# A change to a kernel

A Trainium2 kernel in raw Bass. Each change is traced through the code before it is run; then its result is given, and at the end why.

## The inputs

From the reference program:

~~~python
D_MODEL = 1024
BATCH = 1
SEQ = 512
DEPTH = 2
DEC_BATCH = 8
DEC_SEQ = 1
PAST_LEN = 1024
PAGE_SIZE = 128
N_MIXERS = 2
N_GLA_LAYERS = (DEPTH + 1) // 2
N_NSA_LAYERS = DEPTH // 2
D_FF = 4 * D_MODEL
EPS = 1e-6
GLA_HEADS = 4
GLA_DK_TOT = D_MODEL // 2
GLA_DV_TOT = D_MODEL
GLA_DK = GLA_DK_TOT // GLA_HEADS
GLA_DV = GLA_DV_TOT // GLA_HEADS
GLA_GATE_RANK = 16
GLA_TAU = 16.0
GLA_CHUNK = 64
GLA_IN = 2 * GLA_DK_TOT + 2 * GLA_DV_TOT + GLA_GATE_RANK
NSA_HEADS = 16
NSA_KV_HEADS = 4
NSA_GROUP = NSA_HEADS // NSA_KV_HEADS
HEAD_DIM = D_MODEL // NSA_HEADS
NSA_QD = NSA_HEADS * HEAD_DIM
NSA_KVD = NSA_KV_HEADS * HEAD_DIM
NSA_IN = NSA_QD + 6 * NSA_KVD + 3 * NSA_HEADS
L_CMP = 32
CMP_STRIDE = 16
CMP_HIDDEN = 4 * HEAD_DIM
L_SLC = 64
SLC_RATIO = L_SLC // CMP_STRIDE
N_SEL = 16
WINDOW = 512
NSA_QBLOCK = 64
ROT_DIM = HEAD_DIM // 4
ROPE_THETA = 500000.0
kernel_name = 'gla_nsa_hybrid_step'
~~~

The reference program's inputs, by name, type and shape:

~~~text
x_prompt: float32 [1, 512, 1024]
x_sample: float32 [8, 1, 1024]
state_gla: float32 [1, 8, 4, 128, 256]
cache_k_cmp: float32 [1, 80, 128, 4, 64]
cache_v_cmp: float32 [1, 80, 128, 4, 64]
cache_k_slc: float32 [1, 80, 128, 4, 64]
cache_v_slc: float32 [1, 80, 128, 4, 64]
cache_k_win: float32 [1, 8, 512, 4, 64]
cache_v_win: float32 [1, 8, 512, 4, 64]
page_table: int32 [8, 8]
norm_mix: float32 [2, 1024]
norm_mlp: float32 [2, 1024]
mlp_up: float32 [2, 1024, 4096]
mlp_down: float32 [2, 4096, 1024]
gla_w_in: float32 [1, 1024, 3088]
gla_w_gate2: float32 [1, 16, 512]
gla_b_gate: float32 [1, 512]
gla_g_out: float32 [1, 256]
gla_w_out: float32 [1, 1024, 1024]
nsa_w_in: float32 [1, 1024, 2608]
nsa_b_gate: float32 [1, 48]
nsa_g_q: float32 [1, 64]
nsa_g_k: float32 [1, 3, 64]
nsa_g_kcmp: float32 [1, 64]
nsa_cmp_pe: float32 [1, 2, 32, 64]
nsa_cmp_w1: float32 [1, 2, 32, 64, 256]
nsa_cmp_b1: float32 [1, 2, 256]
nsa_cmp_w2: float32 [1, 2, 256, 64]
nsa_w_out: float32 [1, 1024, 1024]
~~~

## The kernel

This version passes the check below. Parts that the changes do not touch are left out, as marked.

~~~python
import numpy as np
import concourse.bass as bass
from concourse import mybir
from contextlib import ExitStack
F32 = mybir.dt.float32
F32R = mybir.dt.float32r
BF16 = mybir.dt.bfloat16
I32 = mybir.dt.int32
ALU = mybir.AluOpType
ACT = mybir.ActivationFunctionType
AX = mybir.AxisListType
D = 1024
NP = 512
NS = 8
T = NP + NS
HT = T // 2
DC = D // 128
# ... lines 18 to 24 left out
RANK = 16
# ... lines 26 to 47 left out
PANELS = 4
# ... lines 49 to 68 left out
def trunk(nc, ins, outs):
    ctx = ExitStack()
    with ctx:
# ... lines 72 to 100 left out
        identb = carve("identb", 64).bitcast(BF16)
        zerosb = carve("zerosb", 256).bitcast(BF16)
# ... lines 103 to 145 left out
        gh_part = [part("gh_high", at["go"][0], DC, T), part("gh_rest", at["hT"][0], DC, T)]
# ... lines 147 to 149 left out
        wgr_part = [part("wgr_high", at["cum"][0], DC, RANK), part("wgr_rest", at["wgr"][0], DC, RANK)]
# ... lines 151 to 238 left out
        slot = [ctx.enter_context(nc.psum_tensor(f"slot{s}", [128, 2, 512], F32)) for s in range(4)]
        OUT_BANK, CMP_BANK = 4, 5
        slot += [slot[3][:, 0:1, :], slot[3][:, 1:2, :]]
        def sem(name):
            return ctx.enter_context(nc.semaphore(name))
        full = [sem(f"full{s}") for s in range(4)] + [sem("full_out_bank"), sem("full_cmp_bank")]
        free = [sem(f"free{s}") for s in range(4)] + [sem("free_out_bank"), sem("free_cmp_bank")]
# ... lines 246 to 260 left out
        mixed_rest_ready = [sem("mixed_first_rest_ready"), sem("mixed_second_rest_ready")]
# ... lines 262 to 374 left out
        product(("ms", 0), 2)
# ... lines 376 to 397 left out
        def mlp_products(layer):
            product(("ms", 2 * layer + 1), 2)
# ... lines 400 to 416 left out
        product(("ms", 2), 2)
# ... lines 418 to 494 left out
        for n in range(DC):
            product(("nout", n), 2 + n % 2)
# ... lines 497 to 499 left out
        def where(name, i=None, n=0):
            if i is None:
                return turn[name]
            slots, base, per = turn[name]
            s = n % len(slots)
            return slots[s], i * per + (base[s] + n // len(slots))
        def claim(eng, name, i=None, n=0):
            s, k = where(name, i, n)
            if not isinstance(k, int) or k > 0:
                eng.wait_ge(free[s], k)
            return slot[s], full[s]
        def await_product(eng, name, i=None, n=0):
            s, k = where(name, i, n)
            eng.wait_ge(full[s], k + 1)
            return slot[s], free[s]
# ... lines 515 to 539 left out
        def _(sp):
# ... lines 541 to 609 left out
            for n in (UNITS - 1, UNITS - 2):
                sp.wait_ge(full[n % 2], where(("s", n))[1] + 1)
# ... lines 612 to 625 left out
        def _(pool):
# ... lines 627 to 632 left out
            nc.gpsimd.memset(cols("zerosb", 0, 256), 0.0).then_inc(bf_ready, 1)
# ... lines 634 to 649 left out
            nc.gpsimd.tensor_tensor(wgr_part[1][:, :, :], wgr, wgr_part[0][:, :, :].bitcast(F32), ALU.subtract)\
                .then_inc(wgr_rest_ready, 1)
            gla_weights_rest(0)
            for c in range(DC // 2):
                pool.wait_ge(mixed_high_ready, c + 1)
                nc.gpsimd.tensor_tensor(gh_part[1][:, c, :], hT[:, c, :], gh_part[0][:, c, :].bitcast(F32),
                                        ALU.subtract).then_inc(mixed_rest_ready[0], 1)
# ... lines 657 to 718 left out
            for c in range(DC // 2):
                pool.wait_ge(mixed_high_ready, DC + c + 1)
                nc.gpsimd.tensor_tensor(u_part[1][:, c, :], hT[:, c, :], u_part[0][:, c, :].bitcast(F32),
                                        ALU.subtract).then_inc(mixed_rest_ready[0], 1)
            for what, n in steps():
                if what == "z" and n + 2 <= len(chunks):
                    projection_rest(n + 2)
                    if n == 6:
                        pool.wait_ge(mixed_rest_ready[0], DC)
                        pool.wait_ge(mixed_rest_ready[1], DC)
                        pool.wait_ge(rows_known, 1)
                        rows_load(0)
                elif what == "sw":
                    pool.wait_ge(full[where(("sw", n))[0]], where(("sw", n))[1] + 1)
                    nc.gpsimd.tensor_tensor(z4[:, n % 4, :], z4[:, n % 4, :], C("cos"), ALU.mult).then_inc(cos_ready, 1)
                elif what == "gt":
                    pool.wait_ge(full[where(("gt", 0))[0]], where(("gt", 0))[1] + 1)
            for r in range(10):
# ... lines 737 to 739 left out
                for sp in range(8):
                    if r or sp > 1:
                        r0, sp0 = (r, sp - 2) if sp > 1 else (r - 1, sp + 6)
                        pool.wait_ge(full[2 + sp % 2], where(("xt2", r0, sp0))[1] + 1)
                    if (r, sp) == (0, 2):
                        pool.wait_ge(roped, turned[len(chunks)])
                        pool.wait_ge(full[where(("gates", 0))[0]], where(("gates", 0))[1] + 1)
# ... lines 747 to 777 left out
            for m in range(8):
                if m == 0:
                    pool.wait_ge(full[1], where(("s", UNITS - 1))[1] + 1)
                    pool.wait_ge(full[0], where(("s", UNITS - 2))[1] + 1)
# ... lines 782 to 816 left out
        def _(act):
# ... lines 818 to 838 left out
            nc.scalar.activation(wgr_part[0][:, :, :], wgr, ACT.Copy).then_inc(wgr_high_ready, 1)
# ... lines 840 to 846 left out
            root(rstd, ("ms", 0))
            for n in range(1, 4):
                gla_weights_high(n)
            for c in range(DC):
                act.wait_ge(h_ready, c + 1)
                nc.scalar.activation(gh_part[0][:, c, :], hT[:, c, :], ACT.Copy).then_inc(mixed_high_ready, 1)
# ... lines 853 to 880 left out
            def exps_query(h):
# ... lines 882 to 884 left out
                if h >= 2:
                    act.wait_ge(full[1], where(("o", h - 2))[1] + 1)
# ... lines 887 to 924 left out
            for what, h in GLA_STEPS:
                if what == "kt":
                    ps, fr = await_product(act, ("kt", h))
                    if h >= 2:
                        act.wait_ge(full[0], where(("u", h - 2))[1] + 1)
# ... lines 930 to 969 left out
            od = slot[3][:, 1, 0:DC * NS].rearrange("p (b c) -> p c b", b=NS)
# ... lines 971 to 1051 left out
            root(rstd, ("ms", 2))
# ... lines 1053 to 1087 left out
            for what, r, sp in compression_steps():
                kv, g = r // 5, r % 5
                rows_turned = (8 if g < 4 else 2) * HH
                if what == "x":
                    if g == 0:
                        if sp == 0:
                            act.wait_ge(w1_in, 16 * (kv + 1))
                            if kv == 0:
                                act.wait_ge(full[0], where(("gt", 0))[1] + 1)
# ... lines 1097 to 1104 left out
                elif what == "g":
                    ps, fr = await_product(act, ("hid", r))
                    act.wait_ge(bias_ready, kv + 1)
                    if r:
                        act.wait_ge(full[3], where(("c", r - 1))[1] + 1)
# ... lines 1110 to 1145 left out
            for what, n in exps_behind():
# ... lines 1147 to 1161 left out
                elif what == "s":
# ... lines 1163 to 1167 left out
                    if n >= PST:
                        act.wait_ge(full[2], where(("t", n - PST))[1] + 1)
# ... lines 1170 to 1236 left out
            for n in range(4):
                if n == 2:
                    act.wait_ge(full[where("d_o")[0]], where("d_o")[1] + 1)
# ... lines 1240 to 1244 left out
        def _(dve):
# ... lines 1246 to 1268 left out
            def add_squares(n, c):
                dve.wait_ge(sq_ready, DC * n + c + 1)
                if c == 0:
                    if n:
                        dve.wait_ge(full[2], where(("ms", n - 1))[1] + 1)
# ... lines 1274 to 1278 left out
            nc.vector.tensor_copy(identb, C("ident")).then_inc(bf_ready, 1)
# ... lines 1280 to 1290 left out
            for c in range(DC // 2, DC):
                dve.wait_ge(mixed_high_ready, c + 1)
                nc.vector.tensor_tensor(gh_part[1][:, c, :], hT[:, c, :], gh_part[0][:, c, :].bitcast(F32),
                                        ALU.subtract).then_inc(mixed_rest_ready[1], 1)
# ... lines 1295 to 1300 left out
            def decay_exponents(h):
# ... lines 1302 to 1304 left out
                if h >= 2:
                    dve.wait_ge(full[3], where(("at", h - 2))[1] + 1)
                    dve.wait_ge(full[2], where(("kt", h - 2))[1] + 1)
# ... lines 1308 to 1329 left out
            def causal(h):
                ps, fr = await_product(dve, ("at", h))
                if h >= 2:
                    dve.wait_ge(full[1], where(("o", h - 2))[1] + 1)
# ... lines 1334 to 1428 left out
            def feed_forward(layer, before):
                ps, fr = await_product(dve, ("ms", 2 * layer + 1))
# ... lines 1431 to 1462 left out
            for c in range(DC // 2, DC):
                dve.wait_ge(mixed_high_ready, DC + c + 1)
                nc.vector.tensor_tensor(u_part[1][:, c, :], hT[:, c, :], u_part[0][:, c, :].bitcast(F32),
                                        ALU.subtract).then_inc(mixed_rest_ready[1], 1)
# ... lines 1467 to 1512 left out
            for x in xt_part:
                for s in range(2):
                    link(nc.vector.tensor_copy(x[:, s, 512:514], cols("zerosb", 0, 2)))
            link(nc.vector.memset(kcz, 0.0))
            for what, r, sp in compression_steps():
# ... lines 1518 to 1549 left out
                elif what == "ht":
                    hidden = slot[where(("hid", r))[0]]
                    dve.wait_ge(full_mm, 8 * r + 8)
                    if r == 9:
                        dve.wait_ge(full[0], where(("hid", 4))[1] + 1)
# ... lines 1555 to 1588 left out
            for what, n in attention_steps():
                if what == "prep":
# ... lines 1591 to 1594 left out
                    elif n >= 2:
                        dve.wait_ge(full[1], where(("s", 8 * n - 9))[1] + 1)
                        dve.wait_ge(full[0], where(("s", 8 * n - 10))[1] + 1)
# ... lines 1598 to 1613 left out
                elif what == "cs":
# ... lines 1615 to 1620 left out
                    if n:
                        dve.wait_ge(full[CMP_BANK], where(("ct", n - 1))[1] + 1)
# ... lines 1623 to 1678 left out
            win = slot[where("d_win")[0]]
# ... lines 1680 to 1683 left out
            one_over_sum(0, 0)
            link(nc.vector.tensor_scalar(scm, scm, tiny[:, 12:13], None, ALU.mult))
            dve.sem_inc(imp_ready, 1)
            link(nc.vector.memset(pad, 0.0))
            ps, fr = await_product(dve, "imp")
            link(nc.vector.tensor_copy(pad[:, 1:NB + 1], ps[:, 0, 0:NB]))
            dve.sem_inc(fr, 1)
            link(nc.vector.tensor_tensor(pair, pad[:, 1:4 * NBLK + 1], pad[:, 0:4 * NBLK], ALU.add))
            link(nc.vector.tensor_reduce(pslc, pair.rearrange("p (s n) -> p s n", n=4), AX.X, ALU.add))
            free_blocks = pslc[:, 1:NBLK - 2]
            link(nc.vector.tensor_reduce(tiny[:, 9:10], free_blocks, AX.X, ALU.min))
            link(nc.vector.scalar_tensor_tensor(eq, free_blocks, tiny[:, 9:10], C("rank"), ALU.is_equal, ALU.mult))
            link(nc.vector.tensor_reduce(tiny[:, 10:11], eq, AX.X, ALU.max))
            link(nc.vector.tensor_scalar(drop, eq, tiny[:, 10:11], NEG, ALU.is_equal, ALU.mult))
            link(nc.vector.memset(maskrow, 0.0))
            link(nc.vector.tensor_copy(maskrow[:, 4:HH - 4].rearrange("p (s n) -> p s n", n=4),
                                       drop.unsqueeze(2).to_broadcast([128, NBLK - 3, 4])))
            dve.wait_ge(gs_in, 16)
            link(nc.vector.tensor_scalar(scm, scm, gs[:, 0:1], None, ALU.mult))
            ps, fr = await_product(dve, "d_slc")
            link(nc.vector.tensor_tensor(ssl[:, 0:1024].rearrange("p (s n) -> p s n", n=HH),
                                         ps.rearrange("p a (s n) -> p (a s) n", n=HH),
                                         maskrow.unsqueeze(1).to_broadcast([128, CS, HH]), ALU.add))
            dve.sem_inc(fr, 1)
            neg_maximum(2, ssl, 1025)
            probabilities(1, 2, ssl, 1024)
            dve.sem_inc(slc_ready, 1)
            ps, fr = await_product(dve, "d_win")
            link(nc.vector.tensor_copy(swn[:, 0:512], ps[:, 0, :]))
            dve.sem_inc(fr, 1)
            neg_maximum(1, swn, 513)
            probabilities(2, 1, swn, 512)
            dve.sem_inc(dp_ready, 1)
            dve.wait_ge(prob_zero, 1)
            for m in range(0, 4, 2):
                ps, fr = await_product(dve, ("d_pt", m))
                for ins_ in own_keys(nc.vector.tensor_copy, m, ps):
                    last = ins_
                last.then_inc(dpt_ready, 1)
                dve.wait_ge(dpt_ready, m // 2 + 1)
                dve.sem_inc(fr, 1)
            for c in range(DC):
                dve.wait_ge(heads_high_ready, GH + 1 + c + 1)
                nc.vector.tensor_tensor(no_part[1][:, c, 0:NP], no[:, c, 0:NP], no_part[0][:, c, 0:NP].bitcast(F32),
                                        ALU.subtract).then_inc(no_rest_ready, 1)
            ps, fr = await_product(dve, "d_o")
            nc.vector.tensor_copy(o_rows.rearrange("p (a n) -> p a n", a=2), ps[:, :, :]).then_inc(o_rows_ready, 1)
            dve.wait_ge(o_rows_ready, 1)
            dve.sem_inc(fr, 1)
            ps, fr = await_product(dve, "d_ot")
            turned_o = ps[:, 0, 0:256].rearrange("q (g p o h) -> q g p o h", g=4, p=2, o=2)
            for p in range(2):
                for e in range(2):
                    r = slice(64 * e, 64 * e + 64)
                    last = nc.vector.tensor_copy(
                        no[r, 4 * p:4 * p + 4, NP:T].rearrange("q h (g o) -> q h g o", o=2),
                        turned_o[r, :, p, :, 8 * p + 4 * e:8 * p + 4 * e + 4].rearrange("q g o h -> q h g o"))
            last.then_inc(nod_ready, 1)
            dve.wait_ge(nod_ready, 1)
            dve.sem_inc(fr, 1)
            dve.wait_ge(heads_high_ready, GH + 1 + DC + 1)
            nc.vector.tensor_tensor(no_part[1][:, :, NP:T], no[:, :, NP:T], no_part[0][:, :, NP:T].bitcast(F32),
                                    ALU.subtract).then_inc(no_rest_ready, 1)
            add_to_x("nout", X_FF0, 1)
            feed_forward(1, X_NSA)
            for c in range(DC):
                ps, fr = await_product(dve, ("yt", c))
                nc.vector.tensor_copy(yout[:, :, 128 * c:128 * c + 128],
                                      ps[:, 0, :].rearrange("p (t n) -> p t n", t=TT)).then_inc(y_ready, 1)
                nc.vector.tensor_copy(youts[:, 128 * c:128 * c + 128], ps[0:NS, 1, 0:128]).then_inc(y_ready, 1)
                dve.wait_ge(y_ready, 2 * c + 2)
                dve.sem_inc(fr, 1)
        @block.tensor
        def _(pe):
            mm = nc.tensor.matmul
            ident = C("ident")
            def dense(ps, weights, moving, chunks, wait=None):
                for k in range(chunks):
                    if wait is not None:
                        wait(k)
                    for a in range(2):
                        last = mm(ps[0:weights(k).shape[1], a, 0:HT], weights(k), moving(k)[:, HT * a:HT * a + HT],
                                  start=k == 0, stop=k == chunks - 1)
                return last
            def mean_square(n):
                pe.wait_ge(sum_ready, DC * (n + 1))
                ps, fu = claim(pe, ("ms", n))
                dense(ps, lambda k: C("mean_d"), lambda k: sq_sum, 1).then_inc(fu, 1)
            pe.wait_ge(ident_in, 32)
            for c in range(DC):
                if c % (DC // 2) == 0:
                    pe.wait_ge(x_in[c // (DC // 2)], 16)
                ps, fu = claim(pe, ("xt", c))
                for t in range(TT):
                    nc.tensor.transpose(ps[:, 0, 128 * t:128 * t + 128], xin[:, t, 128 * c:128 * c + 128], ident)
                nc.tensor.transpose(ps[:, 1, 0:NS], xins[:, 128 * c:128 * c + 128], ident[0:NS, 0:NS])\
# ... lines 1780 to 1785 stand in the diff
                    if wait is not None:
                        wait(k)
                    for w, m in ((high, x_high), (high, x_rest), (rest, x_high)):
                        for a in range(2):
                            last = mm(ps[0:w.shape[2], a, 0:HT], w[:, k, :], m[:, k, HT * a:HT * a + HT],
                                      start=k == 0 and w is high and m is x_high, stop=k == DC - 1 and w is rest)
# ... lines 1792 to 1798 stand in the diff
                    pe.wait_ge(gw_rest_ready, first_block + n + 1)
                    ps, fu = claim(pe, (name, n))
                    split_products(ps, (high, gw_rest2[:, t % 2, :, columns]), gh_part).then_inc(fu, 1)
                    if n % 4 == 3:
                        pe.wait_ge(fu, where((name, n))[1] + 1)
                        pe.sem_inc(tile_used[t % 2], 1)
            gla_products("gq", 0, GH)
            pe.wait_ge(grank_ready, 1)
            for h in range(GH):
                ps, fu = claim(pe, ("gate", h))
                dense(ps, lambda k: gw2[:, DK * h:DK * h + DK], lambda k: grank, 1).then_inc(fu, 1)
            gla_products("gk", GH, GH)
            for n in range(20):
                t, q = n % 5, n // 5
                if t == 0:
                    pe.wait_ge(gw_rest_ready, 2 * GH + 2 * q + 2)
                rows = 128 if t < TT else NS
                ps, fu = claim(pe, ("gv", n))
                for k in range(DC):
                    high, rest = gw_high2[:, q % 2, k, :], gw_rest2[:, q // 2, k, 256 * (q % 2):256 * (q % 2) + 256]
                    for hp, w in ((0, high), (0, rest), (1, high)):
                        last = mm(ps[0:rows, 0, 0:256], gh_part[hp][:, k, 128 * t:128 * t + rows], w,
                                  start=k == 0 and w is high and hp == 0, stop=k == DC - 1 and hp == 1)
                last.then_inc(fu, 1)
                if n % 10 == 9:
                    pe.wait_ge(fu, where(("gv", n))[1] + 1)
                    pe.sem_inc(tile_used[q // 2], 1)
            gla_products("gr", 4 * 4, DC)
            pe.wait_ge(bf_ready, 3)
            pe.wait_ge(gv_ready, 20)
            def decode_out(b):
                for h in range(GH):
                    pe.wait_ge(s0_new, GH * b + h + 1)
                    for v in range(2):
                        n = DC * b + 2 * h + v
                        last = mm(slot[3][:, 1, n:n + 1], s0[:, b, h, 128 * v:128 * v + 128], gq[:, h, NP + b:NP + b + 1],
                                  start=True, stop=True)
                if b % 4 == 3:
                    last.then_inc(od_full, 1)
            for what, h in GLA_STEPS:
                if what == "kt":
                    pe.wait_ge(gdec_ready, h + 1)
                    ps, fu = claim(pe, ("kt", h))
                    for c in range(TT):
                        last = nc.tensor.transpose(ps[:, 0, 128 * c:128 * c + 128], kd2[:, h % 2, 128 * c:128 * c + 128], ident)
                    last.then_inc(fu, 1)
                elif what == "at":
                    pe.wait_ge(kp_ready, h + 1)
                    ps, fu = claim(pe, ("at", h))
                    mm(ps[:, 0, :], identb, zerosb, start=True, stop=False, skip_group_check=True)
                    for c in range(TT):
                        for s in range(NSUB):
                            w = SUB * (s + 1)
                            i0 = 128 * c + SUB * s
                            last = mm(ps[0:w, 0, i0:i0 + SUB], kp2[:, h % 2, KOFF[s] + w * c:KOFF[s] + w * c + w],
                                      qp2[:, h % 2, i0:i0 + SUB], start=False, stop=c == TT - 1 and s == NSUB - 1,
                                      skip_group_check=True)
                    last.then_inc(fu, 1)
                elif what == "u":
                    pe.wait_ge(kt_ready, h + 1)
                    ps, fu = claim(pe, ("u", h))
                    for c in range(TT):
                        last = mm(ps[:, c // 2, 256 * (c % 2):256 * (c % 2) + 256], kdt2[:, h % 2, c, :],
                                  gv[:, c, DV * h:DV * h + DV], start=True, stop=True)
                    last.then_inc(fu, 1)
                elif what == "o":
                    pe.wait_ge(at_ready, h + 1)
                    pe.wait_ge(st_ready, h + 1)
                    pe.wait_ge(qe_ready, h + 1)
                    ps, fu = claim(pe, ("o", h))
                    for v in range(2):
                        for c in range(TT):
                            o = ps[:, v, 128 * c:128 * c + 128]
                            last = mm(o, gv[:, c, DV * h + 128 * v:DV * h + 128 * v + 128], at2[:, h % 2, c, :],
                                      start=True, stop=c == 0)
                            if c:
                                last = mm(o, sT[:, h % 2, c - 1, 128 * v:128 * v + 128],
                                          qe2[:, h % 2, 128 * c:128 * c + 128], start=False, stop=True)
                    last.then_inc(fu, 1)
                elif what == "vb":
                    if h:
                        decode_out(h - 1)
                    ps, fu = claim(pe, ("vb", h))
                    for a in range(2):
                        last = mm(ps[:, a, :], sel[:, h, :], gv[0:NS, TT, 512 * a:512 * a + 512], start=True, stop=True)
                    last.then_inc(fu, 1)
                elif what == "om":
                    pe.wait_ge(osq_ready, h + 1)
                    ps, fu = claim(pe, ("om", h))
                    for v in range(2):
                        last = mm(ps[:, 0, :], C("mean_v"), osq[:, v, :], start=v == 0, stop=v == 1)
                    last.then_inc(fu, 1)
            decode_out(NS - 1)
            pe.wait_ge(osq_ready, GH + 1)
            ps, fu = claim(pe, "omd")
            squares_d = osq[:, 0, 0:DC * NS].rearrange("p (h v b) -> p h v b", v=2, b=NS)
            for v in range(2):
                last = mm(ps[:, 0, 0:GH * NS], C("mean_v"), squares_d[:, :, v, :], start=v == 0, stop=v == 1)
            last.then_inc(fu, 1)
            for n in range(DC):
# ... lines 1899 to 1904 stand in the diff
                        pe.wait_ge(go_rest_ready["last_head"], 1)
                pe.wait_ge(ow_rest_ready, n + 1)
                ps, fu = claim(pe, ("gout", n))
                split_products(ps, (go_high_w[n % 4], gw_rest2[:, t % 2, :, columns]), go_part, wait).then_inc(fu, 1)
                if n % 4 == 3:
                    pe.wait_ge(fu, where(("gout", n))[1] + 1)
                    pe.sem_inc(tile_used[t % 2], 1)
            def feed_forward(layer):
                mean_square(2 * layer + 1)
                def panel(i, first):
                    for n in range(BLOCKS):
                        pe.wait_ge(w_rest_ready, i * BLOCKS + (PANELS * BLOCKS * layer + n + 1))
                        ps, fu = claim(pe, ("ff", layer), i, n)
                        if first and n == 0:
                            wait = lambda k: pe.wait_ge(h_rest_ready, DC * layer + k + 1)
                        elif n == DC:
                            wait = lambda k: pe.wait_ge(u_rest_ready, i * DC + (PANELS * DC * layer + k + 1))
                        else:
                            wait = None
                        split_products(ps, w_part[n % 4], h_part if n < DC else u_part, wait).then_inc(fu, 1)
                panel(0, True)
                with pe.Fori(1, PANELS) as i:
                    panel(i, False)
            feed_forward(0)
            mean_square(2)
            for what, n in steps():
                kind, j = chunks[n]
# ... lines 1932 to 1937 stand in the diff
                    pe.wait_ge(z_ready, n + 1)
                    ps, fu = claim(pe, ("nm", n))
                    dense(ps, lambda k: C("mean_h"), lambda k: sq4[:, n % 4, :], 1).then_inc(fu, 1)
                elif what == "sw":
                    pe.wait_ge(normed, turned[n] + 1)
                    ps, fu = claim(pe, ("sw", n))
                    dense(ps, lambda k: C("swap"), lambda k: z4[:, n % 4, :], 1).then_inc(fu, 1)
                elif what == "gt":
                    pe.wait_ge(pw_rest_ready, len(chunks) + 1)
                    ps, fu = claim(pe, ("gt", 0))
                    split_products(ps, [w[:, :, 0:48] for w in pw_part[0]], u_part).then_inc(fu, 1)
                elif what == "gates":
                    pe.wait_ge(z_ready, len(chunks) + 1)
                    ps, fu = claim(pe, ("gates", 0))
                    for t in range(5):
                        rows = 128 if t < TT else NS
                        last = nc.tensor.transpose(ps[0:rows, 0, 48 * t:48 * t + 48], z4[0:48, 0, 128 * t:128 * t + rows],
                                                   ident[0:48, 0:48])
                    last.then_inc(fu, 1)
                else:
                    if is_roped[n]:
                        pe.wait_ge(roped, turned[n] + 1)
                    pe.wait_ge(z_ready, n + 1)
                    src = nk[:, {4: 0, 5: 1, 8: 2, 9: 3}[j], :] if j in (4, 5, 8, 9) else z4[:, n % 4, :]
                    ps, fu = claim(pe, ("tok", n))
                    for t in range(TT):
                        nc.tensor.transpose(ps[:, 0, 128 * t:128 * t + 128], src[:, 128 * t:128 * t + 128], ident)
                    nc.tensor.transpose(ps[0:NS, 1, 0:128], src[:, NP:T], ident).then_inc(fu, 1)
            for what, r, sp in compression_steps():
                kv, g = r // 5, r % 5
                nr, nb, seqs = (128, NB, 2) if g < 4 else (NP // CS, NBP, 1)
                hr = nr // seqs
                w = seqs * nb
                if what == "pb":
                    pe.wait_ge(pe_sum_ready, r + 1)
                    ps, fu = claim(pe, ("pb", r))
                    for c in range(2):
                        last = mm(ps[:, 0, c:c + 1], pe_sum[:, 128 * c:128 * c + 128], C("tri")[:, 127:128],
                                  start=True, stop=True)
                    last.then_inc(fu, 1)
                elif what == "x":
                    pe.wait_ge(st_copied, 8 * r + sp + 1)
                    ps, fu = claim(pe, ("xt2", r, sp))
                    for h in range(KV):
                        last = nc.tensor.transpose(ps[:, 0, nr * h:nr * h + nr], st2[0:nr, sp % 2, 128 * h:128 * h + 128],
                                                   ident[0:nr, 0:nr])
                    last.then_inc(fu, 1)
                elif what == "m":
                    if sp == 0:
                        psh, fuh = claim(pe, ("hid", r))
                    pe.wait_ge(xt_rest_ready, 8 * r + sp + 1)
                    if g == 0:
                        pe.wait_ge(w1_rest_ready, 8 * kv + sp + 1)
                    for half in range(2):
                        for wp, xp in ((0, 0), (0, 1), (1, 0)) if g == 4 else ():
                            last = mm(psh[:, 0, 0:256], xt_part[xp][:, sp % 2, half:half + 128],
                                      w1_part[wp][:, 8 * half + sp, :], start=sp == 0 and half == 0 and wp == xp,
                                      stop=sp == 7 and half == 1 and wp == 1)
                        for c in range(2) if g < 4 else ():
                            for wp, xp in ((0, 0), (0, 1), (1, 0)):
                                last = mm(psh[:, c, 0:KV * nr], w1_part[wp][:, 8 * half + sp, 128 * c:128 * c + 128],
                                          xt_part[xp][:, sp % 2, half:half + KV * nr], start=sp == 0 and half == 0 and wp == xp,
                                          stop=sp == 7 and half == 1 and wp == 1)
                    last.then_inc(full_mm, 1)
                    if sp == 7 and g < 4:
                        pe.wait_ge(full_mm, 8 * r + 8)
                        pe.sem_inc(fuh, 1)
                elif what == "ht":
                    s, k = where(("hid", r))
                    pe.wait_ge(hid_rows_ready, kv + 1)
                    for c in range(2):
                        last = nc.tensor.transpose(slot[s][:, 1, 128 * c:128 * c + 128], hid_rows[:, 128 * c:128 * c + 128], ident)
                    last.then_inc(full[s], 1)
                elif what == "c":
# ... lines 2012 to 2015 left out
                    if kv == 0:
                        for h in range(KV):
                            for c in range(2):
                                last = mm(ps[64 * (h % 2):64 * (h % 2) + 64, 0, w * (h // 2):w * (h // 2) + w], w2[:, 0, c, :],
                                          hid_of(c)[:, seqs * h:seqs * h + seqs, 0:nb], start=c == 0, stop=c == 1)
                    else:
                        for b in range(seqs):
                            for h in range(KV):
                                for c in range(2):
                                    last = mm(ps[0:nb, 0, 256 * b + HD * h:256 * b + HD * h + HD],
# ... lines 2026 to 2028 left out
                elif what == "cn":
                    pe.wait_ge(kcz_ready, r + 1)
                    ps, fu = claim(pe, ("cn", r))
                    mm(ps[:, 0, 0:2 * w], C("mean_h"), kcq[:, 0:2 * w], start=True, stop=True).then_inc(fu, 1)
# ... lines 2033 to 2037 left out
            pe.wait_ge(free[3], before_attention)
            for what, n in attention_steps():
                if what == "cs":
# ... lines 2041 to 2043 left out
                    mm(sc, identb, hidden_b[:, t:t + 1, :].to_broadcast([128, 2 * GQ, CW]), start=True, stop=False,
                       skip_group_check=True)
                    for g in range(GQ):
                        last = mm(sc.rearrange("p (e g n) -> p e g n", e=2, g=GQ)[:, :, g, :],
                                  nq[:, 4 * p + g, 128 * t:128 * t + 128], kcz[:, p, :], start=False, stop=g == GQ - 1,
                                  skip_group_check=True)
# ... lines 2050 to 2057 left out
                elif what == "s":
# ... lines 2059 to 2067 left out
                    for part in (ks_high, ks_rest):
                        for a in kinds:
                            mm(scores[:, a, :], qs[:, n // 8 % 2, e, g, :], part[e][:, p, a, 0:w], start=part is ks_high,
                               stop=False, skip_group_check=True)
                    for a in kinds:
                        last = mm(scores[:, a, 128 * t:128 * t + 128], identb,
                                  future_b.unsqueeze(1).to_broadcast([128, a.stop - a.start, 128]), start=False, stop=True,
                                  skip_group_check=True)
# ... lines 2076 to 2086 left out
                elif what == "pv":
                    p, t, g, _ = unit(2 * n)
                    pe.wait_ge(pt_ready, 2 * n + 2)
                    for e in range(2):
                        mm(pso[64 * e:64 * e + 64, 0, 128 * g:128 * g + 128], vcz[:, 2 * p + e, g, :],
                           pct[:, n // 4 % 2, e, :], start=True, stop=False, skip_group_check=True)
                    for a in range(2):
                        for k in range(t + 1):
                            for e in range(2):
                                v = 256 * (3 + 2 * a) + HD * (2 * p + e)
                                last = mm(pso[64 * e:64 * e + 64, 0, 128 * g:128 * g + 128], kvt[:, k, v:v + HD],
                                          ptt[2 * (n % 2) + e][:, k, a, :], start=False, stop=a == 1 and k == t,
                                          skip_group_check=True)
# ... lines 2100 to 2103 left out
            pe.wait_ge(free[OUT_BANK], GROUPS)
            pe.wait_ge(free[CMP_BANK], 2 * GROUPS)
# ... lines 2106 to 2110 left out
            def turn_keys(m):
# ... lines 2112 to 2126 left out
                if p == 1 and half:
                    pe.wait_ge(fu, where(("d_kt", m))[1] + 1)
                    pe.sem_inc(wrows_used if half == 2 else srows_used, 1)
            turn_keys(0)
            turn_keys(1)
            for g in range(4):
                for p in range(2):
                    for o in range(2):
                        r = 64 * o + 32 * p
                        last = mm(psw[r:r + 32, 1, 0:NB + 2], lq4[:, p, 2 * g + o, :], kc[:, p, 2 * g + o, :],
                                  start=g == 0, stop=g == 3, skip_group_check=True)
            last.then_inc(small_full, 1)
            for n, (g, half) in enumerate(jobs):
                if n == 4:
                    pe.wait_ge(imp_ready, 1)
                    ps, fu = claim(pe, "imp")
                    mm(ps[:, 0, 0:NB], C("group"), scm, start=True, stop=True).then_inc(fu, 1)
                if n + 1 < len(jobs):
                    turn_keys(2 * n + 2)
                    turn_keys(2 * n + 3)
                pe.wait_ge(kt_ready, GH + 2 * n + 2)
                out = psw[:, 0, :] if half == 2 else psl[:, half, :]
                for o in range(2):
                    for p in range(2):
                        r = 64 * o + 32 * p
                        keys = kt4[n % 2][p].rearrange("q (s b n) -> q s b n", s=8, b=2)
                        last = mm(out[r:r + 32, :], lq4[:, p, 2 * g + o, :], keys[:, :, o, :], start=g == 0, stop=g == 3,
                                  skip_group_check=True)
                last.then_inc(kt_used, 1)
                if n in (7, 11):
                    pe.wait_ge(kt_used, n + 1)
                    pe.sem_inc(ful if n == 7 else fuw, 1)
            parts = [sslw[:, HH * s:HH * s + 128] for s in range(CS + 1)] + \
                    [swnw[:, HH * s:HH * s + 128] for s in range(RT + 1)] + [scm, pn[:, 8:16], pn[:, 0:8]]
            for m in range(4):
                if m == 0:
                    pe.wait_ge(slc_ready, 1)
                elif m == 2:
                    pe.wait_ge(dp_ready, 1)
                ps, fu = claim(pe, ("d_pt", m))
                for s, part in enumerate(parts[8 * m:8 * m + 8]):
                    o = ps[:, s // 4, 128 * (s % 4):128 * (s % 4) + 128]
                    last = nc.tensor.transpose(o[0:part.shape[1], :], part, ident)
                last.then_inc(fu, 1)
            pso, fuo = claim(pe, "d_o")
            pe.wait_ge(dpt_ready, 2)
            pe.wait_ge(dpt_odd, 2)
            for a in range(2):
                mm(pso[:, a, :], identb, zerosb, start=True, stop=False, skip_group_check=True)
            def weigh(c, g, weights, values, stop=False):
                return mm(pso[32 * c:32 * c + 32, g // 2, 256 * (g % 2):256 * (g % 2) + 256], weights, values,
                          start=False, stop=stop, skip_group_check=True)
            own = lambda p: p[:, g, :, :, :].rearrange("p o x h -> p (o x h)")
            for g in range(4):
                if g % 2:
                    pe.wait_ge(slc_in[2], 16 * (g // 2 + 1))
                else:
                    pe.wait_ge(slc_in[0], 16 * (g // 2 + 3))
                values = slc_values[g % 2].rearrange("q (s x) -> q s x", x=256)
                for s in range(CS):
                    last = weigh(s % 4, g, own(prob[:, s]), values[:, s, :])
                last.then_inc(srows_used, 1)
                for e in range(2):
                    weigh(e, g, own(prob_cmp[0:NB, e]), vc[0:NB, 2 * g + e, :])
                for x, v in ((0, 3), (1, 5)):
                    weigh(2 + x, g, prob_new[0:NS, x, 32 * g:32 * g + 32], kvt[0:NS, TT, 256 * v:256 * v + 256])
            for g in range(4):
                pe.wait_ge(win_in[g % 2], 16 * (g // 2 + 2))
                window = win_rows[g % 2].rearrange("q (s x) -> q s x", x=256)
                for s in range(RT):
                    last = weigh(s % 4, g, own(prob[:, CS + s]), window[:, s, :], stop=s >= 4)
                last.then_inc(wrows_used, 1)
            pe.wait_ge(wrows_used, 8)
            pe.sem_inc(fuo, 1)
            ps, fu = claim(pe, "d_ot")
            pe.wait_ge(o_rows_ready, 1)
# ... lines 2203 to 2208 stand in the diff
                pe.wait_ge(ow_rest_ready, DC + n + 1)
                ps, fu = claim(pe, ("nout", n))
                split_products(ps, (no_high_w[n % 4], gw_rest2[:, t % 2, :, columns]), no_part).then_inc(fu, 1)
                if n % 4 == 3:
                    pe.wait_ge(fu, where(("nout", n))[1] + 1)
                    pe.sem_inc(tile_used[t % 2], 1)
            feed_forward(1)
            pe.wait_ge(x_ready, X_NSA + 4 * DC)
            for c in range(DC):
                ps, fu = claim(pe, ("yt", c))
                for t in range(TT):
                    nc.tensor.transpose(ps[:, 0, 128 * t:128 * t + 128], xT[:, c, 128 * t:128 * t + 128], ident)
                nc.tensor.transpose(ps[0:NS, 1, 0:128], xT[:, c, NP:T], ident).then_inc(fu, 1)
def constants():
    p = np.arange(128)
    tri = (p[:, None] <= p[None, :]).astype(np.float32)
    reset = np.broadcast_to((np.arange(NP) % 128 != 0).astype(np.float32), (128, NP))
    parts = [np.eye(128, dtype=np.float32), tri,
             np.where(p[None, :] > p[:, None], NEG, 0).astype(np.float32),
             np.full((128, 128), 1 / D, np.float32), np.full((128, 128), 1 / DV, np.float32), reset]
    parts.append(((p[:, None] // HD == p[None, :] // HD) / HD).astype(np.float32))
    d = p % HD
    half = HD // 8
    partner = np.where(d < half, p + half, np.where(d < 2 * half, p - half, p))
    parts.append((partner[:, None] == p[None, :]).astype(np.float32).T)
    inv = np.float32(500000.0) ** (-np.arange(half, dtype=np.float32) * np.float32(2.0) / np.float32(2 * half))
    pos = np.concatenate([np.arange(NP), np.full(NS, PAST)]).astype(np.float32)
    angle = (pos[None, :] * inv[d % half][:, None].astype(np.float32)).astype(np.float64)
    turns = (d < 2 * half)[:, None]
    parts.append(np.where(turns, np.cos(angle), 1).astype(np.float32))
    parts.append(np.where(turns, np.where((d < half)[:, None], -1, 1) * np.sin(angle), 0).astype(np.float32))
    parts.append((p[:, None] // GQ == p[None, :] // GQ).astype(np.float32))
    parts.append((p[:, None] // 64 + 2 * (p[:, None] // 8 % 4) == np.arange(NS)[None, :]).astype(np.float32))
    parts.append(np.broadcast_to(np.arange(2, NBLK - 1, dtype=np.float32), (128, NBLK - 3)))
    parts.append((p % (PAGE // CS)).astype(np.float32)[:, None])
    q = np.arange(NP).reshape(TT, 128).T
    end = CS * np.arange(CW) + 2 * CS - 1
    end[NBP:] = NP
    parts.append(np.where(end[None, None, :] <= q[:, :, None], 0, NEG).astype(np.float32).reshape(128, -1))
    sel = np.zeros((NS, NS, 128), np.float32)
    sel[np.arange(NS), np.arange(NS)] = 1
    return np.concatenate(parts, 1), sel.reshape(NS, -1)
def kernel(**inputs):
    from concourse import bacc
    from concourse.bass_utils import run_bass_kernel_spmd
    a = {k: np.asarray(v) for k, v in inputs.items()}
    def tiles(m):
        k, n = m.shape
        return m.reshape(k // 1024, 8, 128, n // 512, 512).transpose(0, 3, 2, 1, 4).reshape(-1, 128, 4096)
    def skinny(m):
        return np.ascontiguousarray(m.reshape(8, 128, -1).transpose(1, 0, 2).reshape(128, -1))
    def columns(v):
        return v.reshape(-1, 128).T
    gin = a["gla_w_in"][0]
    def panels(up, down):
        return np.stack([tiles(up).reshape(PANELS, 2, 128, 4096), tiles(down).reshape(PANELS, 2, 128, 4096)],
                        1).reshape(-1, 128, 4096)
    wt = np.concatenate([tiles(gin[:, :3072]), tiles(a["gla_w_out"][0]), panels(a["mlp_up"][0], a["mlp_down"][0])])
    nin = a["nsa_w_in"][0]
    wq = nin[:, :1024].reshape(D, 2, 2, GQ, HD).transpose(0, 1, 3, 2, 4).reshape(D, 1024)
    wo = a["nsa_w_out"][0].reshape(2, 2, GQ, HD, D).transpose(0, 2, 1, 3, 4).reshape(1024, D)
    wt = np.concatenate([wt, tiles(nin[:, 1024:2560]), tiles(wq), tiles(wo),
                         panels(a["mlp_up"][1], a["mlp_down"][1])])
    w1 = a["nsa_cmp_w1"][0].reshape(2, 16, 128, 256).transpose(0, 2, 1, 3).reshape(2, 128, 4096)
    pe = a["nsa_cmp_pe"][0].reshape(2, 16, 128).transpose(2, 0, 1).reshape(128, 32)
    w2 = a["nsa_cmp_w2"][0].reshape(2, 2, 128, HD).transpose(2, 0, 1, 3).reshape(128, -1)
    both = lambda v: np.concatenate([v, v]).reshape(128, 1)
    rows16 = lambda c: c[0].reshape(-1, CS * KV * HD)
    const, sel = constants()
    arrays = {
        "const": const, "sel": sel, "wt": wt,
        "param": np.concatenate([columns(a["norm_mix"][0]), columns(a["norm_mlp"][0]),
                                 columns(a["norm_mix"][1]), columns(a["norm_mlp"][1]),
# ... lines 2282 to 2306 left out
~~~

## The check

Each version is built for the chip and then run in the instruction-level simulator with its race detector on. The run must end, and the outputs must be finite and agree with the reference within bounds. A version can fail by a data race, a semaphore race, a deadlock, NaN or inf, wrong values, a read of memory that it has not written, or a refusal by the build. The simulator fills memory that was never written with NaN and refuses most reads of bytes that still belong to an earlier tile.

## Change 1, to the kernel above

~~~diff
--- before.py
+++ after.py
@@ -1780,6 +1780,9 @@
                     .then_inc(fu, 1)
             pe.wait_ge(consts_in, 32)
             mean_square(0)
+            def zero_products(ps, n):
+                for _ in range(n):
+                    mm(ps[:, 0, :], identb, zerosb, start=True, stop=True, skip_group_check=True)
             def split_products(ps, weights, x, wait=None):
                 (high, rest), (x_high, x_rest) = weights, x
                 for k in range(DC):
@@ -1792,7 +1795,13 @@
                 return last
             pe.wait_ge(wgr_rest_ready, 1)
             ps, fu = claim(pe, "grank")
-            split_products(ps, wgr_part, gh_part, wait=lambda k: pe.wait_ge(mixed_rest_ready[k // 4], k % 4 + 1)).then_inc(fu, 1)
+            zero_products(ps, 16)
+            def wait_for_rest(k):
+                if k == DC // 2:
+                    pe.wait_ge(free[2], where(("ms", 0))[1] + 1)
+                    zero_products(slot[2], 10)
+                pe.wait_ge(mixed_rest_ready[k // 4], k % 4 + 1)
+            split_products(ps, wgr_part, gh_part, wait=wait_for_rest).then_inc(fu, 1)
             def gla_products(name, first_block, count):
                 for n in range(count):
                     t, columns, high = gla_weights(first_block + n)
@@ -1899,6 +1908,7 @@
                 t, columns = TILE_GLA_OUT + n // 4, slice(128 * (n % 4), 128 * (n % 4) + 128)
                 def wait(k):
                     if n == 0 and k == 0:
+                        zero_products(ps, 20)
                         pe.wait_ge(go_rest_ready["heads"], 3)
                         pe.wait_ge(go_rest_ready["decode"], 1)
                     elif n == 0 and k == 2 * GH - 2:
@@ -1932,6 +1942,8 @@
                 if what == "z":
                     pe.wait_ge(pw_rest_ready, n + 1)
                     ps, fu = claim(pe, ("z", n))
+                    if n == 0:
+                        zero_products(ps, 22)
                     split_products(ps, pw_part[n % 2], u_part,
                                    wait=(lambda k: pe.wait_ge(mixed_rest_ready[k // 4], DC // 2 + k % 4 + 1)) if n == 0 else None).then_inc(fu, 1)
                 elif what == "nm":
@@ -2203,6 +2215,8 @@
             for m in range(8):
                 last = mm(ps[:, 0, 32 * m:32 * m + 32], o_rows[:, 128 * m:128 * m + 128], fold, start=True, stop=True)
             last.then_inc(fu, 1)
+            ps, fu = claim(pe, ("nout", 0))
+            zero_products(ps, 5)
             pe.wait_ge(no_rest_ready, DC + 1)
             for n in range(DC):
                 t, columns = TILE_NSA_OUT + n // 4, slice(128 * (n % 4), 128 * (n % 4) + 128)
~~~

### Trace

1. Hunks in order.
 - Hunk 1 defines `zero_products(ps, n)`: n matmuls of `identb` by `zerosb` into bank 0 of a slot, `start=True, stop=True`, no increment.
 - Hunk 2 runs 16 of them in the `grank` slot. It replaces the lambda by `wait_for_rest`, which at k=4 waits on `free[2]` and puts 10 zero products in `slot[2]`.
 - Hunk 3 runs 20 in the `gout` slot, inside `wait(0)` for n=0.
 - Hunk 4 runs 22 in the slot of `z` 0.
 - Hunk 5 claims `nout` 0 early and runs 5 there, before the wait on `no_rest_ready`.

2. Legality of the operands. `identb` is 64 fp32 columns seen as 128 bf16, and `zerosb` is 256 fp32 columns seen as 512 bf16. The output `ps[:, 0, :]` is [128, 512] fp32, exactly one 2 KiB bank. The passing line `mm(ps[:, 0, :], identb, zerosb, start=True, stop=False, skip_group_check=True)` under `at` uses the same operands and output shape, and the Trainium skill's PSUM page allows an output of up to one bank. Both matmul operands are in SBUF. Legal.

3. First reads of `zerosb`. The PE's `pe.wait_ge(bf_ready, 3)` still stands after `gla_products("gr", ...)`, and the new reads under `grank` come before it. Is the memset complete by then? Pool issues `memset(cols("zerosb", 0, 256), 0.0)` at the start of its block, and later the `tensor_tensor` that carries `wgr_rest_ready`. The PE runs `pe.wait_ge(wgr_rest_ready, 1)` just before `grank`. The GPSIMD page says consecutive instructions are no barrier between cores. It also says that each core begins N+1 only after its own share of N, and that an instruction completes when all eight cores are done. So completion of the later subtraction implies that every core finished its share of the memset. The wait closes this for `zerosb`, by an order through one engine rather than by `bf_ready`.

4. First reads of `identb`. DVE writes it with `nc.vector.tensor_copy(identb, C("ident")).then_inc(bf_ready, 1)`. Which earlier PE wait covers that? `mean_square(0)` runs `pe.wait_ge(sum_ready, DC * (n + 1))`, which is 8, before `grank`. In the DVE block `def add_squares` breaks off at its `c == 0` branch, five lines are left out, and the `identb` copy follows. Eleven left-out lines then lead to the `gh_part[1]` loop. Five lines are about what the rest of `add_squares` needs (first case, else case, increment), so the calls `add_squares(0, c)` most likely stand after the copy. The calls themselves are not printed.

5. If so, is an increment of a later DVE instruction proof that the earlier copy has landed? The Trainium skill's VectorE queue is strict FIFO. The passing code relies on this too: four copies to `no` are followed by `last.then_inc(nod_ready, 1)`, and the readers wait only on counts that follow from it. Eight `sum_ready` increments after the copy thus cover it. What remains is the position of the unseen calls.

6. The `grank` slot. `claim(pe, "grank")` waits for the slot's earlier consumers before the zero products. Then `split_products` starts k=0 with `start=True` in each bank, on rows 0:16 and columns 0:260. The zeros in bank 0 are overwritten there, since `first_mm` clears the bits of the bank and quadrant. Later k values accumulate on the fresh data. The value is unchanged.

7. The middle trip, k=4. `pe.wait_ge(free[2], where(("ms", 0))[1] + 1)` demands that the `ms` 0 consumer has released slot 2; `product(("ms", 0), 2)` shows that slot. Can it block for ever? ACT runs `root(rstd, ("ms", 0))` before it writes `gh_part[0]`, and k=0..3 has already waited for `mixed_rest_ready[0]`, which is downstream of that. So no cycle arises.

8. Could the 10 zero products hit live data in slot 2? The next claimer of slot 2 is PE itself, later in its own stream, and it needs the same count of `free[2]`. No `full[2]` increment is made, so readers such as `add_squares` with `dve.wait_ge(full[2], ...)` keep their counts. The one danger is `grank` itself being in slot 2: the bank would then be zeroed between k=3 and k=4 and half the sum lost. The `product` call for `grank` is left out. With `grank` in slot 2, its own claim would already have waited for exactly this `free[2]` value; the explicit second wait only has a purpose for another slot. Nothing printed shows the fault.

9. `free[2]` as a semaphore race: could another increment meet the wait? Further releases of slot 2 require a later product there, which PE issues only after this point. The count is exact.

10. `gout`, n=0. `wait` is called from `split_products`, after `ps, fu = claim(pe, ("gout", n))` in the same iteration, so the closure sees the new `ps`. The zero products precede the first `start=True`, but now also precede `go_rest_ready["decode"]`. Does that expose the decode outputs, which are untracked by claims? They sit in `slot[3][:, 1, ...]`, bank 1. The zero products write bank 0 only, whichever slot is used, and bank 0's readers are covered by the claim. A read of bank 1 beside a write of bank 0 is no bank conflict.

11. `z`, n=0. The zeros follow `claim(pe, ("z", n))` and precede k=0 with `start=True`. The consumer waits for `full`, which only the last real matmul increments. Unchanged result.

12. `nout` 0. `claim` only waits and returns handles, so the second claim in the loop merely repeats `free[2] >= k`; `product(("nout", n), 2 + n % 2)` puts n=0 in slot 2. Does the earlier claim depend on `nout`? DVE releases `d_win`, `d_pt` 0 and 2, `d_o` and `d_ot` before its `add_to_x("nout", ...)`, and ACT releases `d_pt` 1 and 3 without waiting for `nout`, so it does not. If `d_ot` sits in slot 2, `dve.sem_inc(fr, 1)` comes after `dve.wait_ge(nod_ready, 1)`, and its reads are finished. `full[2]` is untouched, so the final loop's first real product still signals.

13. Later `identb` and `zerosb` reads (`gout`, `z`, `nout`): all follow `bf_ready` 3, and the passing code reads both again at `d_o`, so their bytes stay valid up to `nout`.

14. Weighing. No count changes, every zero product lies in a claimed or released bank before a `start=True`, and no cycle arises. The riskiest access is the `grank` read of `identb` and `zerosb` ahead of `bf_ready`; `pe.wait_ge(wgr_rest_ready, 1)` covers `zerosb`, and `pe.wait_ge(sum_ready, DC * (n + 1))` covers `identb` if the unseen calls follow the copy. If not, a data race would be met first. The forecast is a pass, with that reservation.

Verdict before the run: it passes the check (chance of passing: 80 in 100).

### Result

The version passed the check. It also gave the right result on a Trainium2 chip.

## Why change 1 passed

A near version deadlocked:

~~~text
DeadlockException: Deadlock detected!
simulate(): machine quiescent with 14 timeline(s) still parked — deadlock:
  Core 0: PE waits for DVE, DVE waits for PE.
  The program has branches, so an instruction said to be still to come may never run.
  Core 0: PE is stuck at I-15301 (EventSemaphore, just before kernel.py:1793): no_rest_ready (Sem144) is 8 and must be >= 9. DVE I-6062 (TensorTensor, kernel.py:1745) would add 1, but comes 5 instructions after I-6055, where DVE is stuck.
  Core 0: DVE is stuck at I-6055 (TensorCopy, kernel.py:1738): full1 (
~~~

From that version to this one:

~~~diff
--- before.py
+++ after.py
@@ -1758,7 +1758,4 @@
             mm = nc.tensor.matmul
             ident = C("ident")
-            def zero_products(ps, n):
-                for _ in range(n):
-                    mm(ps[:, 0, :], identb, zerosb, start=True, stop=True, skip_group_check=True)
             def dense(ps, weights, moving, chunks, wait=None):
                 for k in range(chunks):
@@ -1784,4 +1781,7 @@
             pe.wait_ge(consts_in, 32)
             mean_square(0)
+            def zero_products(ps, n):
+                for _ in range(n):
+                    mm(ps[:, 0, :], identb, zerosb, start=True, stop=True, skip_group_check=True)
             def split_products(ps, weights, x, wait=None):
                 (high, rest), (x_high, x_rest) = weights, x
@@ -2213,9 +2213,9 @@
             ps, fu = claim(pe, "d_ot")
             pe.wait_ge(o_rows_ready, 1)
-            ps, fu = claim(pe, ("nout", 0))
-            zero_products(ps, 5)
             for m in range(8):
                 last = mm(ps[:, 0, 32 * m:32 * m + 32], o_rows[:, 128 * m:128 * m + 128], fold, start=True, stop=True)
             last.then_inc(fu, 1)
+            ps, fu = claim(pe, ("nout", 0))
+            zero_products(ps, 5)
             pe.wait_ge(no_rest_ready, DC + 1)
             for n in range(DC):
~~~

Hunk 5 could most easily have broken, because `ps, fu = claim(pe, ("nout", 0))` rebinds two names that the `d_ot` block also uses. In this version the rebinding stands after `last.then_inc(fu, 1)`. The eight `mm(ps[:, 0, 32 * m:32 * m + 32], ...)` therefore still write the slot of `d_ot` and raise its `full`. The loop's own claim of `nout` 0 then returns the same slot 2 and the same count.

In the near version the claim came before those eight products. They went to slot 2, given by `product(("nout", n), 2 + n % 2)`, and by the code their increment went to `full[2]`. The message has DVE stuck at I-6055 on `full1`. That is the wait of `await_product(dve, "d_ot")`, whose increment was misdirected: the copy at line 1738 stands seven lines above the `tensor_tensor` at line 1745, as the copy to `no` under `d_ot` does. PE had `no_rest_ready` at 8, from the loop over `DC`, and needed `DC + 1` = 9. The ninth increment, I-6062, comes behind I-6055, so each engine waited for the other.

The rule comes from the code: where a reader uses `await_product`, the `full` of the slot it awaits must be incremented behind the product. The other insertions add no increment, and each stands before the real product's first `start=True` or, in `wait_for_rest`, in a slot already released through `free[2]`.

The trace in hindsight. The forecast was right. Step 12 decided hunk 5: it found that the second claim repeats the first and that DVE frees `d_ot` without needing `nout`. It did not check that `ps` and `fu` were rebound only after the last use for `d_ot`, which is the point the near version broke.

Its doubt "If `d_ot` sits in slot 2" is settled by `full1` in the message: slot 1. Steps 4 and 5 rested on unseen calls of `add_squares`, and step 8 on the unseen slot of `grank`. Step 13 has evidence only as far as `d_o`, which stands before `nout`: that nothing overwrites `identb` or `zerosb` between the two is not printed. The pass, with the race detector on, shows no fault there in the simulator, and the chip run gave the right result. It does not show which unseen line orders the accesses.

To carry over. When a claim is moved ahead and assigns names such as `ps` and `fu` again, check that every use meant for the earlier product, above all its `then_inc(fu, 1)`, stands before the new assignment.
